# A change to a kernel

A Trainium2 kernel in Tile. Each change is traced through the code before it is run; then its result is given, and at the end why.

## The inputs

From the reference program:

~~~python
D_MODEL = 1024
BATCH = 1
SEQ = 256
DEPTH = 2
CHUNK = 64
Q_BLOCK = 128
HEAD_DIM = 64
NEG_INF = -1e30
LN_EPS = 1e-5
RMS_EPS = 1e-6
MLA_HEADS = 8
MLA_Q_RANK = 384
MLA_KV_RANK = 256
MLA_NOPE = 64
MLA_ROPE = 32
MLA_V = 64
ROPE_THETA = 10000.0
SWA_HEADS = 8
SWA_KV_HEADS = 2
SWA_WINDOW = 128
SWA_LEFT_CHUNKS = SWA_WINDOW // CHUNK
FOX_HEADS = 8
CK_HEADS = 8
CK_LEFT_CHUNKS = 8
REL_MAX = 256
REL_TABLE = REL_MAX + CHUNK
D_FF = -(-8 * D_MODEL // (3 * 256)) * 256
DEEPNORM_ALPHA = (2 * DEPTH) ** 0.25
DEEPNORM_BETA = (8 * DEPTH) ** -0.25
AB_SPLITS = (MLA_Q_RANK, MLA_KV_RANK, MLA_ROPE, SWA_HEADS * HEAD_DIM, SWA_KV_HEADS * HEAD_DIM, SWA_KV_HEADS * HEAD_DIM)
CD_SPLITS = (FOX_HEADS * HEAD_DIM,) * 3 + (FOX_HEADS,) + (CK_HEADS * HEAD_DIM,) * 3
AB_MIX = MLA_HEADS * MLA_V + SWA_HEADS * HEAD_DIM
CD_MIX = (FOX_HEADS + CK_HEADS) * HEAD_DIM
DEPTH_2 = 1
HEAD_DIM_2 = 128
MOBA_HEADS = 6
MOBA_BLOCK = 256
MOBA_TOPK = 3
MOBA_QCHUNK = 32
GMLP_GROUPS = 6
def setup_inputs(seed=0):
    out = dict(first_inputs(seed))
    for name, value in second_inputs(seed + 1).items():
        if name != "x":
            out[name + "_2"] = value
    return out
def setup_inputs(seed=0):
    import zlib
    import numpy as np
    out = dict(_drawn_inputs(seed))
    spreads = {}
    factors = {'ab_q_norm': 8.0,
     'ab_kv_norm': 8.0,
     'ab_sinks': 8.0,
     'cd_rel_bias': 7.386,
     'mem_norm_g_2': 8.0,
     'gmlp_ln_g_2': 5.837,
     'b_spatial_2': 4.113}
    for name, (base, spread) in spreads.items():
        noise = np.random.default_rng([zlib.crc32(name.encode()), seed]).standard_normal(out[name].shape)
        drawn = base * np.exp(spread * noise) if base else spread * noise
        out[name] = jnp.asarray(drawn.astype(out[name].dtype))
    for name, factor in factors.items():
        out[name] = (out[name] * factor).astype(out[name].dtype)
    return out
~~~

## The kernel

This version passes the check below. Parts that the changes do not touch are left out, as marked.

~~~python
import bisect
import heapq
from contextlib import ExitStack, contextmanager
import numpy as np
import concourse.bass as bass
import concourse.tile as tile
from concourse import mybir
from concourse._compat import with_exitstack
F32 = mybir.dt.float32
F32R = mybir.dt.float32r
AF = mybir.ActivationFunctionType
OP = mybir.AluOpType
AX = mybir.AxisListType
D = 1024
S = 256
KT = D // 128
DFF = 2816
FT = DFF // 128
ALPHA = 4.0 ** 0.25
BIG = 1e30
HUGE = 3.0e38
MLA_SCALE = 96.0 ** -0.5
HD_SCALE = 64.0 ** -0.5
HD2_SCALE = 128.0 ** -0.5
CH = 1032
SLOTS = 26
FIRST = 24
WARM = 7
WSIZE = (1024 * 1440 + 384 * 768 + 256 * 1024 + 1024 * 1024 + 1024 * 3080 + 1024 * 1024
         + 2 * 3 * 1024 * DFF + 1024 * 9472 + 1024 * 1024 + 768 * 1024 * 2 + 512 * 1024 + 1024 * 1024
         + 2 * S * D)
def ar(a, n):
    return list(range(a, a + n))
class Order:
    SLACK = 600.0
    LAT = {("PE", "ACT"): 200.0, ("PE", "DVE"): 200.0, ("DVE", "ACT"): 130.0, ("ACT", "DVE"): 140.0,
           ("ACT", "PE"): 220.0 + SLACK, ("DVE", "PE"): 210.0 + SLACK, ("DVE", "POOL"): 200.0, ("POOL", "DVE"): 60.0, ("POOL", "PE"): 200.0,
           ("DVE", "DVE"): 130.0}
    TABLE = {AF.Silu: "silu", AF.Exp: "exp", AF.Tanh: "exp", AF.Ln: "ln"}
    DMA_LAT = 1900.0
    DMA_RATE = 340.0
    AHEAD = 16000.0
    PATIENCE = {"DVE": 150.0, "ACT": 400.0}
    RESERVE = {'a': 1, 's2': 6, 's1': 3, 'si': 1, 's12': 1, 'h': 3}
    class Eng:
        def __init__(self, order, name, real):
            self._o, self._n, self._r = order, name, real
        def __getattr__(self, m):
            return lambda *a, **k: self._o.add(self._n, self._r, m, a, k)
    def __init__(self, nc):
        self.ops, self.tiles, self.masks = [], {}, {}
        self.shift, self.pe, self.one = 0, [], None
        E = Order.Eng
        self.tensor, self.vector = E(self, "PE", nc.tensor), E(self, "DVE", nc.vector)
        self.scalar, self.gpsimd = E(self, "ACT", nc.scalar), E(self, "POOL", nc.gpsimd)
        self.sync = E(self, "SP", nc.sync)
    @contextmanager
    def bundle(self, cost):
        self.one = (cost, [])
        yield
        self.one = None
    def tile(self, pool, shape, dt, name, tag, bufs):
        t = pool.tile(shape, dt, name=name, tag=tag, bufs=bufs)
        f = int(np.prod(shape[1:]))
        psum = t.space == bass.MemoryType.PSUM
        self.tiles[t.tensor.name] = dict(tag=tag, bufs=bufs, f=f, psum=psum, w=[], r=[], users=set(), no=None)
        return t
    def region(self, ap, full):
        t = self.tiles.get(ap.tensor.name)
        if t is None:
            return None
        f = t["f"]
        step, num = ap.ap[0]
        p0, f0 = divmod(ap.offset, step)
        key = (f, p0, num, f0, tuple(ap.ap[1:])) if not full else (f,)
        m = self.masks.get(key)
        if m is None:
            if full:
                m = (1 << (4 * f)) - 1
            else:
                idx = np.array([f0])
                for st, n in ap.ap[1:]:
                    idx = (idx[:, None] + st * np.arange(n)[None, :]).reshape(-1)
                b = np.zeros(f, np.uint8)
                b[idx] = 1
                one = int.from_bytes(np.packbits(b, bitorder="little").tobytes(), "little")
                m = 0
                for q in range(p0 // 32, (p0 + num - 1) // 32 + 1):
                    m |= one << (q * f)
            self.masks[key] = m
        return t, m
    @staticmethod
    def cost(eng, m, a, k, aps):
        n = lambda ap: int(np.prod(ap.shape[1:]))
        if eng == "PE":
            if m == "transpose":
                return 109.0
            lhsT, rhs = a[1], a[2]
            cols, rows = n(lhsT), n(rhs)
            if lhsT.dtype == F32R:
                return max(rows, 128) * 0.4453 + 4.0
            return 4 * max(rows, 32) * 0.4219 + 2.0
        if m == "dma_start":
            return 60.0
        w = n(aps[0])
        half = 115.0 if aps[0].shape[0] <= 64 else 0.0
        psum = any(x.space == bass.MemoryType.PSUM for x in aps)
        if eng == "ACT":
            e = (51 if aps[1].space == bass.MemoryType.PSUM else 94) + 0.833 * w + half
            return e + 93 * (("accum_out" in k) + isinstance(k.get("bias"), bass.AP) + isinstance(k.get("scale"), bass.AP))
        if eng == "DVE":
            if m == "reciprocal":
                return 100.0
            if m in ("bn_stats", "tensor_reduce"):
                return 70 + 1.04 * n(a[1])
            ptrs = 65 * sum(1 for x in list(a[2:]) + list(k.values()) if isinstance(x, bass.AP) and n(x) == 1 and w > 2)
            if m == "tensor_tensor_reduce":
                return 69 + 1.04 * w
            if m in ("tensor_copy", "tensor_scalar") and not psum:
                return 65 + 0.52 * w + ptrs
            return 69 + 1.04 * w + ptrs + half
        if m == "tensor_tensor":
            return 460.0
        return 250.0
    def add(self, eng, real, m, a, k):
        ap_in = [x for x in list(a[1:]) + [v for kk, v in k.items() if kk not in ("out", "accum_out")]
                 if isinstance(x, bass.AP)]
        ap_out = [x for x in [a[0] if a else k["out"]] + ([k["accum_out"]] if "accum_out" in k else [])]
        if self.one and self.one[1]:
            o = self.one[1][0]
            assert o["eng"] == eng == "PE"
            o["calls"].append((real, m, a, k))
        else:
            o = dict(i=len(self.ops), eng=eng, calls=[(real, m, a, k)], deps=set(), tiles=set(),
                     prio=len(self.ops) + self.shift)
        for aps, wr in ((ap_in, False), (ap_out, True)):
            for ap in aps:
                full = ap.tensor.name in self.tiles and self.tiles[ap.tensor.name]["psum"] and eng != "PE"
                got = self.region(ap, full)
                if got is None:
# ... lines 141 to 151 left out
                else:
                    t["r"].append((o["i"], mask))
                t["users"].add(o["i"])
                o["tiles"].add(ap.tensor.name)
        o["deps"].discard(o["i"])
        if self.one:
            if self.one[1]:
                return
            self.one[1].append(o)
        o["cost"] = self.one[0] if self.one else self.cost(eng, m, a, k, ap_out + ap_in)
        if eng == "PE":
            self.pe.append((self.pe[-1][0] + o["cost"] if self.pe else o["cost"], o["i"]))
        if m == "dma_start":
            if not k.pop("early", False):
                j = bisect.bisect(self.pe, (self.pe[-1][0] - self.AHEAD if self.pe else 0.0, 0))
                if self.pe:
                    o["deps"].add(self.pe[max(j, min(FIRST, len(self.pe))) - 1][1])
            big = a[0] if a[0].tensor.name in self.tiles else a[1]
            o["bytes"] = int(np.prod(big.shape)) * 4
        self.ops.append(o)
    def issue(self):
        ops = self.ops
        left = [len(o["deps"]) for o in ops]
        users = [[] for _ in ops]
        for o in ops:
            for d in o["deps"]:
                users[d].append(o["i"])
        tags = {}
        order = {}
        for o in ops:
            for t in sorted(o["tiles"]):
                if t not in order:
                    order[t] = len(order)
        for t in sorted(order, key=order.get):
            d = self.tiles[t]
            g = tags.setdefault(d["tag"], dict(free=d["bufs"], seq=[], next=0, wait=[]))
            d["no"] = len(g["seq"])
            g["seq"].append(t)
            d["got"], d["left"] = False, len(d["users"])
        engs = ("PE", "DVE", "ACT", "POOL", "SP")
        ready = {e: [] for e in engs}
        free_at = {e: 0.0 for e in engs}
        unissued = [len(o["deps"]) for o in ops]
        due = [0.0] * len(ops)
        soon = {e: set() for e in engs}
        dma = 0.0
# ... lines 198 to 202 left out
        def need(o):
            want = {}
            for t in o["tiles"]:
                d = self.tiles[t]
                if not d["got"]:
                    want.setdefault(d["tag"], []).append(t)
            for tag, ts in want.items():
                g = tags[tag]
                r = self.RESERVE.get(tag)
                last = max(self.tiles[t]["no"] for t in ts)
                before = sum(1 for t in g["seq"][g["next"]:last] if not self.tiles[t]["got"] and t not in ts)
                if g["free"] < len(ts) + (min(before, r) if r is not None else (10 ** 6 if before else 0)):
                    return tag
            return want
        def wake(g):
            for e, it in g["wait"]:
                heapq.heappush(ready[e], it)
            g["wait"] = []
        while done < len(ops):
            for e in engs:
                if free_at[e] > now:
                    continue
                held = []
                while ready[e]:
                    it = heapq.heappop(ready[e])
                    o = ops[it[1]]
                    wait = self.PATIENCE.get(e)
                    if wait and any(ops[u]["prio"] < it[0] and now < due[u] < min(now + wait, now + o["cost"]) for u in soon[e]):
                        held.append(it)
                        continue
                    want = need(o)
                    if isinstance(want, str):
                        tags[want]["wait"].append((e, it))
                        continue
                    for tag, ts in want.items():
                        g = tags[tag]
                        g["free"] -= len(ts)
                        for t in ts:
                            self.tiles[t]["got"] = True
# ... lines 242 to 302 left out
                    for t in ops[i]["tiles"]:
# ... lines 304 to 313 left out
class Net:
    def __init__(self, tc, ctx, a):
# ... lines 316 to 318 left out
        P = lambda name, bufs, **k: ctx.enter_context(tc.tile_pool(name=name, bufs=bufs, **k))
        pools = {}
        def pool(name, bufs, **k):
            p = P(name, bufs, **k)
            return lambda shape, dt, tag, bufs=bufs: self.nc.tile(p, shape, dt, self.nm(tag), tag, bufs)
        self.rawp = pool("raw", 5)
        self.one = pool("one", 1)
# ... lines 326 to 333 left out
    def nm(self, s):
        self.n += 1
        return f"{s}{self.n}"
    def h(self, shape, dt=F32):
        return self.hp(shape, dt, tag="h")
    def small(self, *shape):
        return self.sp([128, *shape], F32, tag="s%d" % int(np.prod(shape)),
                            bufs={1: 8, 2: 16, 3: 2, 12: 2, 16: 2}[int(np.prod(shape))])
    def pg(self):
        return self.ps([128, 512], F32, tag="g", bufs=4)
    def pa(self):
        return self.ps([128, 512], F32, tag="a", bufs=4)
    def block(self, spec, nk, nc_, out=None, pool=None):
        nc = self.nc
        raw = self.raw(spec, nk, nc_, pool)
        if out is None:
            wh = self.hp([128, nk, nc_], F32R, tag="h")
            wl = self.hp([128, nk, nc_], F32R, tag="h")
        else:
            wh, wl = out
        nc.scalar.activation(wh, raw, AF.Copy)
        nc.vector.tensor_tensor(wl, raw, wh.bitcast(F32), op=OP.subtract)
        return wh, wl
    def raw(self, spec, nk, nc_, pool=None):
        nc = self.nc
        n = nk * nc_
        raw = pool([128, nk, nc_], F32, tag="h") if pool else self.rawp([128, nk, nc_], F32, tag="raw")
        src = self.a["wstream"][self.off:self.off + 128 * n].rearrange("(p n) -> p n", p=128)
        nc.sync.dma_start(raw.rearrange("p a b -> p (a b)"), src, early=True)
        self.off += 128 * n
        self.specs.append(spec)
        return raw
    def w(self, name, li, rows, cols, pool=None):
        n = len(cols)
        kc = max(1, CH // n)
        out = []
        for k0 in range(0, len(rows), kc):
            r = rows[k0:k0 + kc]
            wh, wl = self.block((name, li, r, cols), len(r), n, pool=pool)
            out += [(wh[:, i, :], wl[:, i, :]) for i in range(len(r))]
        return out
    def kt(self, n, base=0):
        return [ar(base + 128 * k, 128) for k in range(n)]
    def gx(self, out, x, w, first=True, last=True):
        mm = self.nc.tensor.matmul
        n = len(w)
        for i, ((xh, xl), (wh, wl)) in enumerate(zip(x, w)):
            mm(out, xh, wh, start=first and i == 0, stop=False)
            mm(out, xh, wl, start=False, stop=False)
            mm(out, xl, wh, start=False, stop=last and i == n - 1)
    def gw(self, out, x, w, c0, m=128):
        mm = self.nc.tensor.matmul
        n = len(w)
        for i, ((xh, xl), (wh, wl)) in enumerate(zip(x, w)):
            mm(out, wh[:, c0:c0 + m], xh, start=i == 0, stop=False)
            mm(out, wl[:, c0:c0 + m], xh, start=False, stop=False)
            mm(out, wh[:, c0:c0 + m], xl, start=False, stop=i == n - 1)
    def hilo(self, hi, lo, src, scale=None):
        if scale is None:
            self.nc.scalar.activation(hi, src, AF.Copy)
            self.nc.vector.tensor_tensor(lo, src, hi.bitcast(F32), op=OP.subtract)
        else:
            self.nc.scalar.activation(hi, src, AF.Copy, scale=scale)
            self.nc.vector.scalar_tensor_tensor(lo, src, scale, hi.bitcast(F32), op0=OP.mult, op1=OP.subtract)
    def tok(self, xk, t):
        return [(hi[:, t * 128:(t + 1) * 128], lo[:, t * 128:(t + 1) * 128]) for hi, lo in xk]
    def new_xT(self):
        t = self.one([128, 2, KT, S], F32R, tag="xT")
        return t, [(t[:, 0, k, :], t[:, 1, k, :]) for k in range(KT)]
    def to_xT(self, src, t, xt):
        nc = self.nc
        for hf in range(2):
            p = self.pa()
            for j in range(4):
                k = 4 * hf + j
                nc.tensor.transpose(p[:, j * 128:(j + 1) * 128], src[:, k * 128:(k + 1) * 128], self.ident)
            pv = p.rearrange("p (k n) -> p k n", k=4)
            self.hilo(xt(0, hf)[:, :, t * 128:(t + 1) * 128], xt(1, hf)[:, :, t * 128:(t + 1) * 128], pv)
    def bcast(self, name, n, off=0, tile_=None):
        if tile_ is None:
            tile_ = self.gbp([128, n], F32, tag="gb")
        src = self.a[name]
        self.nc.sync.dma_start(tile_, bass.AP(tensor=src.tensor, offset=src.offset + off, ap=[[0, 128], [1, n]]))
        return tile_
    def rstd(self, var, eps, scale=1.0, r=None):
        nc = self.nc
        v = self.small(1)
        nc.vector.tensor_scalar(v, var, scale, eps, op0=OP.mult, op1=OP.add)
        r = self.small(1) if r is None else r
        nc.gpsimd.tensor_tensor(r, v, self.mhalf, op=OP.pow)
        return r
    def resid_ln(self, t, banks, g, b, xt):
        nc, V = self.nc, self.nc.vector
# ... lines 427 to 437 left out
        V.scalar_tensor_tensor(x, y, r, b, op0=OP.mult, op1=OP.add)
        if xt is not None:
            self.to_xT(x, t, xt)
    def sumsq(self, src):
        ss = self.small(1)
        n = src.shape[-1]
        y = self.tmpp([128, D], F32, tag="y", bufs=1)
        self.nc.scalar.activation(y[:, :n], src, AF.Square, accum_out=ss)
        return ss
    def probs(self, L, exps, rs, nm, sign, blocks, es=None, lo=None):
        nc = self.nc
        src, L = L
        for c0, c1, t in exps:
            nc.scalar.activation(L[:, c0:c1], src[:, c0:c1], AF.Exp, bias=nm[:, t:t + 1], scale=sign,
                                 accum_out=rs[:, t:t + 1])
        if es is not None:
# ... lines 454 to 458 left out
        p = self.pa()
        n = len(blocks)
        for i, c in enumerate(blocks):
            nc.tensor.transpose(p[:, i * 128:(i + 1) * 128], L[:, c:c + 128], self.ident)
# ... lines 463 to 468 left out
        return pt
    def logits(self, qk, s):
        n = len(qk) - 1
        return ([(s[:, 0:128], q[:, 0:128], k[:, 0:128], i == 0, i == n) for i, (q, k) in enumerate(qk)]
                + [(s[:, 128:384], q[:, 128:256], k, i == 0, i == n) for i, (q, k) in enumerate(qk)])
    def mms(self, calls):
        for out, l, r, first, last in calls:
            self.nc.tensor.matmul(out, l, r, start=first, stop=last)
    def soft(self, s, bias, sign=-1.0, sink=None):
        nc, V = self.nc, self.nc.vector
        L = self.lp([128, 512], F32, tag="L")
        nm = self.small(2)
        red, init = (OP.min, HUGE) if sign < 0 else (OP.max, -HUGE)
        if sink is not None:
            init = sink[0]
        exps = [(0, 128, 0), (128, 384, 1)]
        for c0, c1, t in exps:
            V.tensor_tensor_reduce(L[:, c0:c1], s[:, c0:c1], bias[:, c0:c1], 1.0, init, op0=OP.add, op1=red,
                                   accum_out=nm[:, t:t + 1])
        if sign > 0:
            V.tensor_scalar(nm, nm, -1.0, None, op0=OP.mult)
        es = None
        if sink is not None:
            es = self.small(2)
            nc.scalar.activation(es, nm, AF.Exp, bias=sink[1], scale=1.0)
        rs = self.small(2)
        return self.probs((L, L), exps, rs, nm, sign, [0, 128, 256], es)
    def values(self, pt, v, out):
        return [(out, v[0], pt[:, 0:256], True, False), (out[:, 128:256], v[1], pt[:, 256:384], False, True)]
    def head(self, qk, bias, v, out, sign=-1.0, sink=None):
        s = self.pa()
        self.mms(self.logits(qk, s))
        self.mms(self.values(self.soft(s, bias, sign, sink), v, out))
    def head_pairs(self, pairs, sign=-1.0, rows=False):
        weave = lambda c: [x for ab in zip(*c) for x in ab]
        s = [[self.pa(), self.pa()] for _ in pairs]
        c = [[self.logits(qk[g], sp[g]) for g in range(2)] for (qk, _, _, _), sp in zip(pairs, s)]
        if rows:
            with self.nc.bundle(340.0 + sum((654.0 if len(qk[0]) == 1 else 180.0 * len(qk[0])) for qk, _, _, _ in pairs)):
                for x in c:
                    self.mms(weave(x))
        else:
            for x in c:
                self.mms(x[0])
                self.mms(x[1])
        pt = [[self.soft(sp[g], bias(g), sign, sink[g]) for g in range(2)] for (_, bias, _, sink), sp in zip(pairs, s)]
        po = [self.pa() for _ in pairs]
        with self.nc.bundle(350.0 + 654.0 * len(pairs)):
            for p, pts, (_, _, v, _) in zip(po, pt, pairs):
                self.mms(weave([self.values(pts[g], v[g], p[g * 64:g * 64 + 64, 0:256]) for g in range(2)]))
        return po
    def head_full(self, q, k, v, out, row):
        nc, V = self.nc, self.nc.vector
        s = self.pa()
        for t in range(2):
            c = slice(t * 128, (t + 1) * 128)
            self.gx(s[:, t * 256:(t + 1) * 256], [(q[0][:, c], q[1][:, c])], [k])
        nm = self.small(2)
        L = self.lp([128, 512], F32, tag="L")
        lo = self.lp([128, 512], F32R, tag="L")
        for t in range(2):
            V.tensor_tensor_reduce(L[:, t * 256:(t + 1) * 256], s[:, t * 256:(t + 1) * 256], row, 1.0, -HUGE,
                                   op0=OP.mult, op1=OP.max, accum_out=nm[:, t:t + 1])
        V.tensor_scalar(nm, nm, -1.0, None, op0=OP.mult)
        rs = self.small(2)
        pt = self.probs((L, L), [(0, 256, 0), (256, 512, 1)], rs, nm, 1.0, [0, 256, 128, 384], lo=lo)
        self.gw(out, [(pt[:, c:c + 256], lo[:, c:c + 256]) for c in (0, 256)], v, 0)
    def start(self):
        nc, one = self.nc, self.one
        T = lambda name, shape: one(shape, F32, name)
        xt, self.xT = self.new_xT()
        self.xt0 = xt
        self.w_first = []
        rows = self.kt(KT)
        cols = ar(0, 384) + ar(1312, 128)
        z = self.tmpp([128, 128], F32, tag="si")
        nc.vector.memset(z, 0.0)
# ... lines 546 to 549 left out
        for k in range(KT):
            hl = self.h([128, 2, 512], F32R)
            if k == 0:
                rx = self.raw(("xT", 0, rows[:1], None), 1, S, self.hp)[:, 0]
                rw = self.raw(("ab_w_in", 0, rows[:1], cols), 1, 512, self.hp)[:, 0]
            else:
                r = self.raw(("xw", 0, rows[k:k + 1], cols), 1, S + 512, self.hp)[:, 0]
                rx, rw = r[:, 0:S], r[:, S:]
            nc.scalar.activation(xt[:, 0, k, :], rx, AF.Copy)
# ... lines 559 to 564 left out
            nc.vector.tensor_tensor(xt[:, 1, k, :], rx, xt[:, 0, k, :].bitcast(F32), op=OP.subtract)
            w.append((hl[:, 0], hl[:, 1]))
        self.g1 = w
        self.ident = T("ident", [128, 128])
# ... lines 569 to 572 left out
    def mask(self, name):
        m = self.one([128, 384], F32, tag="mask")
        self.nc.sync.dma_start(m, self.a[name])
        return m
    def btile(self, name):
        b = self.one([128, 8, 384], F32, tag="B")
        self.nc.sync.dma_start(b, self.a[name])
        return b
    def rope(self, out, x, cos, sin):
        V = self.nc.vector
        n = x.shape[1]
        ab = self.lp([128, 2, n, 32], F32, tag="L")
        a, b = ab[:, 0], ab[:, 1]
        V.tensor_tensor(a, x, cos, op=OP.mult)
        V.tensor_tensor(b[:, :, 0:16], x[:, :, 16:32], sin[:, :, 0:16], op=OP.mult)
        V.tensor_tensor(b[:, :, 16:32], x[:, :, 0:16], sin[:, :, 16:32], op=OP.mult)
        V.tensor_tensor(out, a, b, op=OP.add)
    def norm_T(self, src, g, n, dst):
        nc, V = self.nc, self.nc.vector
        nk = n // 128
        tok = self.h([128, 2, n])
        for t in range(2):
            ss = self.sumsq(src[t])
            r = self.rstd(ss, 1e-6, 1.0 / n)
            V.scalar_tensor_tensor(tok[:, t, :], src[t], r, g, op0=OP.mult, op1=OP.mult)
        for t in range(2):
            p = self.pa()
# ... lines 600 to 603 left out
    def mixer_ab(self):
        nc, V, A = self.nc, self.nc.vector, self.nc.scalar
        a, xT = self.a, self.xT
        rows = self.kt(KT)
# ... lines 608 to 624 left out
        for t in range(2):
            self.gx(p2[t][:, 0:288], self.tok(xT, t), w)
        rq = self.one([128, 2, 4, 128], F32, tag="rope")
        rope_t = rq.rearrange("p t a (b c) -> p t (a b c)", c=32)
        nc.sync.dma_start(rope_t[:, :, 0:128], a["rope1"].rearrange("p (t n) -> p t n", t=2))
# ... lines 630 to 653 left out
        G = [slice(0, 64), slice(64, 128)]
        def swa(j):
            return ([[(qTs[r, j, :], kTs[r, :])] for r in G], lambda g: Bs[:, 4 * g + j, :],
                    [[vs[:, t, r] for t in range(2)] for r in G],
                    [(sk[:, 1, hh:hh + 1], sk[:, 0, hh:hh + 1]) for hh in (j, 4 + j)])
# ... lines 659 to 689 left out
        for j in range(2):
            src = p[64:96, 0:256][:, None, :].to_broadcast([32, 4, S])
            if j:
                V.tensor_copy(kTm[j][64:96], src)
            else:
                A.activation(kTm[j][64:96], src, AF.Copy)
        vm = self.h([128, 2, 512])
        w = self.w("ab_w_ukv", 0, self.kt(2), [c for hh in range(8) for c in ar(hh * 128 + 64, 64)])
# ... lines 698 to 712 left out
        def mla(j):
            hs = (2 * j, 2 * j + 1)
            return ([[(qTm[hh // 4][:, hh % 4, :], kTm[hh // 4][:, hh % 4, :])] for hh in hs], lambda g: mm_,
                    [[vm[:, t, hh * 64:hh * 64 + 64] for t in range(2)] for hh in hs], (None, None))
        for j0 in (0, 2):
            oT = self.h([128, 2, 2, S], F32R)
            for i, po in enumerate(self.head_pairs([mla(j0), mla(j0 + 1)])):
                self.hilo(oT[:, 0, i, :], oT[:, 1, i, :], po[:, 0:256])
                o.append((oT[:, 0, i, :], oT[:, 1, i, :]))
        krows = [ar(512 + 64 * j, 64) + ar(512 + 64 * (4 + j), 64) for j in range(4)] + self.kt(4)
        return o, krows
    def out_proj(self, name, li, o, krows, last_units, done, last_cols=(0, 512, 1024)):
        nk = len(o)
        cols = [(0, 512, 1024), last_cols]
        banks = [[(self.pg()[:, 0:c1 - c0], c0, c1) for c0, c1 in zip(c[:-1], c[1:])] for c in cols]
        def part(t, bank, j, w):
            p, c0, c1 = bank
            for i in range(2):
                wk = [(w[i][0][:, c0:c1], w[i][1][:, c0:c1])]
                self.gx(p, self.tok(o[j + i:j + i + 1], t), wk, j + i == 0, j + i == nk - 1)
        held = []
        for j in range(0, nk, 2):
# ... lines 735 to 739 left out
            else:
                held.append((j, w))
        for t in range(2):
            for bank in banks[t]:
                for j, w in held:
                    part(t, bank, j, w)
            done(t, [(p, slice(c0, c1)) for p, c0, c1 in banks[t]])
    def ln_tail(self, gname, bname, li, full, then=None):
        g = self.bcast(gname, D, li * D)
        b = self.bcast(bname, D, li * D)
        xt = None
        if full:
            tl, self.xT = self.new_xT()
            xt = lambda i, hf: tl[:, i, 4 * hf:4 * hf + 4, :]
        def done(t, banks):
            self.resid_ln(t, banks, g, b, xt)
            if then is not None:
                then(t)
        return done
    def ffn(self, li, nx, last_units, tail):
        nc, V, A = self.nc, self.nc.vector, self.nc.scalar
        xT, rows = self.xT, self.kt(KT)
        hid = [self.h([128, 2, 2, S], F32R) for _ in range(FT // 2)]
        ws = {}
        def load(f):
            b = []
            for k0 in (0, 4):
                wh, wl = self.block(("ffn", li, rows[k0:k0 + 4], f), 4, 256)
                b += [(wh[:, i, :], wl[:, i, :]) for i in range(4)]
            return b
        def split(f, src):
            hd = hid[f // 2]
            self.hilo(hd[:, 0, f % 2, :], hd[:, 1, f % 2, :], src)
        ws = [load(f) for f in range(nx)]
        ps = [self.pg() for f in range(nx)]
# ... lines 775 to 797 left out
    def mixer_cd(self):
        nc, V, A = self.nc, self.nc.vector, self.nc.scalar
        a, xT, rows = self.a, self.xT, self.kt(KT)
        vc, vf = (self.h([128, 2, 512]) for _ in range(2))
        zf = self.one([128, 2, 8], F32, tag="zf")
        allc = ar(2568, 512) + ar(1024, 512) + ar(1536, 8)
        ws = [self.w("cd_w_in", 0, rows, allc[g * 258:(g + 1) * 258]) for g in range(4)]
        for t in range(2):
            for g in range(4):
                p = self.pg()
                self.gx(p[:, 0:258], self.tok(xT, t), ws[g])
                for dst, lo, hi in ((vc[:, t, :], 0, 512), (vf[:, t, :], 512, 1024), (zf[:, t, :], 1024, 1032)):
                    c0, c1 = max(lo, g * 258), min(hi, (g + 1) * 258)
                    if c0 < c1:
                        A.activation(dst[:, c0 - lo:c1 - lo], p[:, c0 - g * 258:c1 - g * 258], AF.Copy)
        bf = self.one([128, 8], F32, tag="bf")
        self.bcast("cd_b_forget", 8, tile_=bf)
        V.tensor_tensor(zf, zf, bf[:, None, :].to_broadcast([128, 2, 8]), op=OP.add)
        az, ls = self.small(2, 8), self.small(2, 8)
        V.scalar_tensor_tensor(az, zf, -1.0, zf, op0=OP.mult, op1=OP.max)
        A.activation(az, az, AF.Exp, scale=-1.0)
        A.activation(az, az, AF.Ln, bias=1.0, scale=1.0)
        V.scalar_tensor_tensor(ls, zf, 0.0, az, op0=OP.min, op1=OP.subtract)
        tri = self.h([128, S])
        nc.sync.dma_start(tri, a["tri"])
        p = self.pa()
        nc.tensor.matmul(p[:, 0:8], tri[:, 0:128], ls[:, 0, :], start=True, stop=True)
        nc.tensor.matmul(p[:, 8:16], tri[:, 128:256], ls[:, 0, :], start=True, stop=False)
        nc.tensor.matmul(p[:, 8:16], tri[:, 0:128], ls[:, 1, :], start=False, stop=True)
        cum = self.lp([128, 2, 8, 32], F32, tag="L")
        V.tensor_copy(cum, p[:, 0:16].rearrange("p (t h) -> p t h", t=2)[:, :, :, None].to_broadcast([128, 2, 8, 32]))
        sel = self.one([128, 6], F32, "sel")
        nc.sync.dma_start(sel, a["row_sel"])
        sums = []
        for j in range(2):
            p = self.pa()
            for t in range(2):
                nc.tensor.transpose(p[:, t * 128:(t + 1) * 128],
                                    cum[:, t, 4 * j:4 * j + 4, :].rearrange("p h n -> p (h n)"), self.ident)
            hl = self.h([128, 2, S], F32R)
            kq = self.h([128, 2, S], F32R)
            hi, lo = hl[:, 0, :], hl[:, 1, :]
            self.hilo(hi, lo, p[:, 0:256])
            for i in range(2):
                c = 3 * i
                y = self.tmpp([128, S], F32, tag="si")
                A.activation(y, hi.bitcast(F32), AF.Identity, scale=sel[:, c:c + 1], bias=sel[:, c + 2:c + 3])
                V.scalar_tensor_tensor(kq[:, i, :], lo.bitcast(F32), sel[:, c + 1:c + 2], y, op0=OP.mult, op1=OP.add)
            sums.append(kq)
        cm = self.mask("causal_mask")
        Bc = self.btile("ck_bias")
        o = []
        def pair(cq, ck, scale, j):
            out = []
            for c0, sc in ((cq, scale), (ck, None)):
                w = self.w("cd_w_in", 0, rows, ar(c0 + 128 * j, 256))
                p = self.pg()
                for i in range(2):
                    self.gw(p[:, i * 256:(i + 1) * 256], xT, w, i * 128)
                t = self.h([128, 2, 2, S], F32R)
                self.hilo(t[:, 0], t[:, 1], p.rearrange("p (a n) -> p a n", a=2), sc)
                out.append(t)
            return out
        def heads(j, fox, v, q, k):
            oT = self.h([128, 2, 2, S], F32R)
            def args(i):
                h0 = 2 * (j + i)
                qk = [[(q[r, a, i, :], k[r, b, i, :]) for a, b in ((0, 0), (1, 0), (0, 1))]
                      for r in (slice(0, 64), slice(64, 128))]
                if fox:
                    for g in range(2):
                        r = slice(64 * i + 32 * g, 64 * i + 32 * g + 32)
                        qk[g].append((sums[j // 2][r, 1, :], sums[j // 2][r, 0, :]))
                return (qk, lambda g: cm if fox else Bc[:, h0 + g, :],
                        [[v[:, t, hh * 64:hh * 64 + 64] for t in range(2)] for hh in (h0, h0 + 1)], (None, None))
            for i, po in enumerate(self.head_pairs([args(0), args(1)], sign=-1.0 if fox else 1.0, rows=True)):
                self.hilo(oT[:, 0, i, :], oT[:, 1, i, :], po[:, 0:256])
                o.append((oT[:, 0, i, :], oT[:, 1, i, :]))
        for fox, c0, v in ((False, 1544, vc), (True, 0, vf)):
            for j in (0, 2):
                qk = pair(c0, c0 + 512, -HD_SCALE if fox else HD_SCALE, j)
                heads(j, fox, v, *qk)
        krows = self.kt(4, 512) + self.kt(4)
        return o, krows
    def mem_prep(self):
        nc, V, A = self.nc, self.nc.vector, self.nc.scalar
        g = self.one([128, KT], F32, "gm")
        nc.sync.dma_start(g, self.a["mem_norm_g_t"])
        tl, self.mT = self.new_xT()
        for k0 in (0, 4):
            raw = self.raw(("memT", 0, self.kt(4, 128 * k0), None), 4, S)
            for k in range(4):
                hi, lo = tl[:, 0, k0 + k, :], tl[:, 1, k0 + k, :]
                A.activation(hi, raw[:, k, :], AF.Copy, scale=g[:, k0 + k:k0 + k + 1])
                V.scalar_tensor_tensor(lo, raw[:, k, :], g[:, k0 + k:k0 + k + 1], hi.bitcast(F32),
                                       op0=OP.mult, op1=OP.subtract)
        self.mr = []
        p = self.pa()
        for t in range(2):
            m = self.h([128, D])
            nc.sync.dma_start(m, self.a["mem_2"][t * 128:(t + 1) * 128, :])
            self.mr.append(self.rstd(self.sumsq(m), 1e-6, 1.0 / D, self.one([128, 1], F32, "mr%d" % t)))
            nc.tensor.transpose(p[:, t * 128:(t + 1) * 128], self.mr[t].to_broadcast([128, 128]), self.ident)
        self.mrow = self.one([128, S], F32, tag="B")
        V.tensor_copy(self.mrow, p[:, 0:256])
    def mem_kv(self):
        A, mT = self.nc.scalar, self.mT
        rows = self.kt(KT)
# ... lines 906 to 919 left out
    def norm2_prep(self):
        self.g2 = self.bcast("norm_g_2", D)
        self.xt2 = [[self.h([128, 4, S], F32R) for _ in range(2)] for _ in range(2)]
    def norm2(self, t):
        V = self.nc.vector
        ss = self.sumsq(self.res[:, t, :])
        r = self.rstd(ss, 1e-6, 1.0 / D)
        y = self.tmpp([128, D], F32, tag="y", bufs=1)
        V.scalar_tensor_tensor(y, self.res[:, t, :], r, self.g2, op0=OP.mult, op1=OP.mult)
        self.to_xT(y, t, lambda i, hf: self.xt2[i][hf])
    def block2(self, mk, mv):
        nc, V, A = self.nc, self.nc.vector, self.nc.scalar
        a, rows = self.a, self.kt(KT)
        xt = self.xt2
        xT = [(xt[0][k // 4][:, k % 4, :], xt[1][k // 4][:, k % 4, :]) for k in range(KT)]
        rope_t = self.one([128, 2, 2, 4, 32], F32, tag="rope")
        nc.sync.dma_start(rope_t.rearrange("p t a h c -> p (t a h c)"), a["rope2"])
        cm = self.mask_causal
        W2 = "w_in_2"
        qk = []
        for j in range(3):
            w = self.w(W2, 0, rows, ar(256 * j, 256) + ar(768 + 256 * j, 256))
# ... lines 942 to 951 left out
            for i in range(2):
# ... lines 953 to 957 left out
                A.activation(q[:, 2 * i:2 * i + 2, :], p.rearrange("p (a n) -> p a n", a=2), AF.Copy)
            qk.append(q)
        va = [self.h([128, 768]) for _ in range(2)]
        vb = self.one([128, 2, 768], F32, tag="xT")
        for g0 in range(3):
            lo = g0 * 512
            cols = [c for c in (ar(1536, 768) + ar(3840, 768))[lo:lo + 512]]
            w = self.w(W2, 0, rows, cols)
            for t in range(2):
                p = self.pg()
                self.gx(p, self.tok(xT, t), w)
                c0 = min(max(768 - lo, 0), 512)
                if c0:
                    A.activation(va[t][:, lo:lo + c0], p[:, 0:c0], AF.Copy)
# ... lines 972 to 974 left out
        def gated(po, c0, dst, hh):
            w = self.w(W2, 0, rows, ar(c0 + 128 * hh, 128))
            p = self.pg()
            self.gw(p[:, 0:256], xT, w, 0)
            th = self.tmpp([128, S], F32, tag="si")
            A.activation(th, p[:, 0:256], AF.Tanh, scale=0.5)
            V.scalar_tensor_tensor(th, th, 1.0, p[:, 0:256], op0=OP.add, op1=OP.mult)
            return th
        def finish(po, th, hi, lo):
            V.tensor_tensor(th, th, po, op=OP.mult)
            self.hilo(hi, lo, th)
        for hh in range(6):
            if hh % 2 == 0:
                oT = self.h([128, 2, 2, S], F32R)
            po = self.pa()[:, 0:256]
            q = qk[hh // 2]
            self.head([(q[:, hh % 2, :], q[:, 2 + hh % 2, :])], cm,
                      [va[t][:, hh * 128:(hh + 1) * 128] for t in range(2)], po)
            th = gated(po, 2304, None, hh)
            hi, lo = oT[:, 0, hh % 2, :], oT[:, 1, hh % 2, :]
            finish(po, th, hi, lo)
            oa.append((hi, lo))
        qc = [self.h([128, 4, S], F32R) for _ in range(2)]
        for j in (0, 2):
# ... lines 999 to 1022 left out
        for t in range(2):
# ... lines 1024 to 1030 left out
            V.tensor_tensor(vb[:, t, :], vb[:, t, :], gg, op=OP.mult)
        obt = self.one([128, 6, 2, S], F32R, tag="B")
        ob = []
        for g0 in range(6):
# ... lines 1035 to 1039 left out
            V.tensor_tensor(mx, p[:, 0:256].rearrange("p (t n) -> p t n", t=2),
                            bsp[:, g0, :][:, None, :].to_broadcast([128, 2, 128]), op=OP.add)
            mx = mx.rearrange("p t n -> p (t n)")
            w = self.w(W2, 0, rows, ar(3072 + 128 * g0, 128) + ar(4608 + 128 * g0, 128))
# ... lines 1044 to 1052 left out
            self.hilo(hi, lo, th)
            ob.append((hi, lo))
        tl, yT = self.new_xT()
        for f in range(KT):
# ... lines 1057 to 1061 left out
            self.gw(pc[:, 0:256], xT, w, 0)
            cols = ar(128 * f, 128)
            w = self.w("w_branch_c_2", 0, self.kt(4), cols)
            self.gw(pc[:, 256:512], oc, w, 0)
            w = self.w("w_branch_a_2", 0, self.kt(6), cols)
            self.gw(pb[:, 0:256], oa, w, 0)
            w = self.w("w_branch_b_2", 0, self.kt(6), cols)
            self.gw(pb[:, 256:512], ob, w, 0)
            th = self.lp([128, 512], F32, tag="L")
# ... lines 1071 to 1079 left out
        def done(t, banks):
            x = self.res[:, t, :]
            y, xg = self.tmpp([128, D], F32, tag="y", bufs=1), self.h([128, D])
            n = len(banks)
            ss = self.small(n)
            for i, (p, c) in enumerate(banks):
# ... lines 1086 to 1096 left out
            for hf, queue in enumerate((nc.scalar, nc.sync)):
                c = slice(hf * 512, (hf + 1) * 512)
                queue.dma_start(a["out"][t * 128:(t + 1) * 128, c], xg[:, c])
        self.out_proj("w_out_2", 0, yT, rows, 4, done, (0, 512, 768, 1024))
# ... lines 1101 to 1103 left out
        def dump():
            for t in range(2):
                nc.sync.dma_start(a["out"][t * 128:(t + 1) * 128, :], self.res[:, t, :])
# ... lines 1107 to 1117 left out
        def tail():
            self.mem_prep()
            self.norm2_prep()
            return self.ln_tail("ln2_g", "ln2_b", 1, False, None if stop == 4 else self.norm2)
# ... lines 1122 to 1127 left out
def consts():
    f = np.float32
    i = np.arange(128)
    q = np.arange(S)
    c = {}
    c["ident"] = np.eye(128, dtype=f)
    def tri_cols(m):
        return np.ascontiguousarray(np.concatenate([m[0:128, 0:128], m[128:256, :]], axis=-1))
    big = f(BIG)
    chunk = np.where(q[None, :] // 64 <= q[:, None] // 64, f(0), big).astype(f)
    c["mla_mask"] = tri_cols(chunk)
    c["causal_mask"] = tri_cols(np.where(q[None, :] <= q[:, None], f(0), big).astype(f))
    dq = q[:, None] - q[None, :]
    dc = q[:, None] // 64 - q[None, :] // 64
    ok = (dc >= 0) & (dc <= 2)
    b = [tri_cols(np.where(ok, f(2.0 ** -(h + 1)) * np.abs(dq).astype(f), big).astype(f)) for h in range(8)]
    c["swa_bias"] = np.ascontiguousarray(np.stack(b, 1))
    pos = np.arange(S, dtype=f)
    def rope(theta, rot):
        inv = (f(theta) ** (-np.arange(0, rot, 2, dtype=f) / f(rot))).astype(f)
        ang = pos[:, None] * inv[None, :]
        co, si = np.cos(ang), np.sin(ang)
        return np.concatenate([co, co], 1).astype(f), np.concatenate([-si, si], 1).astype(f)
    co, si = rope(10000.0, 32)
    s = f(-MLA_SCALE)
    r1 = np.stack([co * s, si * s, co, si], 1).reshape(2, 128, 128)
    c["rope1"] = np.ascontiguousarray(r1.transpose(1, 0, 2).reshape(128, 256)).astype(f)
    co, si = rope(500000.0, 32)
    s = f(-HD2_SCALE)
    r2 = np.stack([np.stack([x * s, x * s, x, x], 1) for x in (co, si)], 1)
    c["rope2"] = np.ascontiguousarray(r2.reshape(2, 128, 256).transpose(1, 0, 2).reshape(128, 512)).astype(f)
    sel = np.zeros((128, 6), f)
    sel[0::32, 0], sel[1::32, 1], sel[2::32, 2], sel[3::32, 2] = 1, 1, 1, 1
    sel[2::32, 3], sel[3::32, 4], sel[0::32, 5], sel[1::32, 5] = -1, -1, 1, 1
    c["row_sel"] = sel
    c["tri"] = np.ascontiguousarray(np.concatenate([(i[:, None] <= i[None, :]), np.ones((128, 128), bool)], 1).astype(f))
    ci = np.clip(dq, -63, 256) + 63
    ci = np.where(dc >= 0, ci, 320)
    c["_ck_idx"] = tri_cols(ci)
    return c
DIRECT = ["ab_q_norm", "ab_kv_norm", "ab_sinks", "cd_b_forget", "ln1_g", "ln1_b", "ln2_g", "ln2_b", "norm_g_2",
          "final_norm_g_2", "gmlp_ln_g_2"]
def layout(inputs):
    out = {k: v for k, v in consts().items() if k[0] != "_"}
    idx = consts()["_ck_idx"]
    for k in DIRECT:
        out[k] = np.ascontiguousarray(inputs[k]).reshape(-1)
    out["b_spatial_2"] = np.ascontiguousarray(inputs["b_spatial_2"]).reshape(-1)
    out["x"] = np.ascontiguousarray(inputs["x"][0])
    out["mem_2"] = np.ascontiguousarray(inputs["mem_2"][0])
    out["mem_norm_g_t"] = np.ascontiguousarray(np.asarray(inputs["mem_norm_g_2"]).reshape(KT, 128).T)
    rb = np.concatenate([inputs["cd_rel_bias"][0], np.full((1, 8), -BIG, np.float32)], 0)
    out["ck_bias"] = np.ascontiguousarray(rb[idx].transpose(0, 2, 1))
    out["w_spatial_t"] = np.ascontiguousarray(inputs["w_spatial_2"][0].transpose(2, 0, 1))
    return out
def pack(inputs, specs):
    parts = []
    for name, li, rows, cols in specs:
        r = np.asarray(rows)
        if name == "xT":
            blk = inputs["x"][0].T[r.reshape(-1)]
        elif name == "memT":
            blk = inputs["mem_2"][0].T[r.reshape(-1)]
        elif name == "xw":
            blk = np.concatenate([inputs["x"][0].T[r.reshape(-1)], inputs["ab_w_in"][li][r.reshape(-1)][:, np.asarray(cols)]], 1)
        elif name == "ffn":
            c = slice(cols * 128, cols * 128 + 128)
            blk = np.concatenate([inputs["ffn_w_gate"][li][r.reshape(-1), c], inputs["ffn_w_up"][li][r.reshape(-1), c]], 1)
        else:
            blk = inputs[name][li][r.reshape(-1)]
            if len(cols) != blk.shape[1] or cols[0]:
                blk = blk[:, np.asarray(cols)]
        blk = blk.reshape(len(rows), 128, -1).transpose(1, 0, 2)
        parts.append(np.ascontiguousarray(blk).reshape(-1))
    return np.concatenate(parts)
@with_exitstack
def emit(ctx, tc, aps, stop=99):
    net = Net(tc, ctx, aps)
    net.run(stop)
    net.nc.issue()
    return net.specs
def kernel(**inputs):
# ... lines 1210 to 1214 left out
    aps = {k: nc.dram_tensor(f"in_{k}_dram", v.shape, mybir.dt.from_np(v.dtype), kind="ExternalInput").ap()
           for k, v in arrays.items()}
    aps["wstream"] = nc.dram_tensor("in_wstream_dram", (WSIZE,), F32, kind="ExternalInput").ap()
    aps["out"] = nc.dram_tensor("out_0_dram", (S, D), F32, kind="ExternalOutput").ap()
# ... lines 1219 to 1225 left out
~~~

## The check

Each version is built for the chip and then run in the instruction-level simulator with its race detector on. The run must end, and the outputs must be finite and agree with the reference within bounds. A version can fail by a data race, a semaphore race, a deadlock, NaN or inf, wrong values, a read of memory that it has not written, or a refusal by the build. The simulator fills memory that was never written with NaN and refuses most reads of bytes that still belong to an earlier tile. Tile gives a tile its slot at its first write; tiles of one tag take their slots in the order in which the code first writes them, while other ready work may be reordered; a deadlock over slots is found when the kernel is built. The race detector takes semaphore waits and drains, with what follows from them, as order. Queue order serves between TensorE's matmuls and transposes, except in the row-tile case below; on another engine it does not order a compute instruction's write after an earlier compute instruction's read, whatever the distance. It also counts as data races, when nothing orders them, two engines on one PSUM bank and 32-partition quadrant, reads included; two matmuls from different row tiles of one tiling mode into one bank and quadrant; and two Pool instructions in which different Q7 cores both read or both write the same 16 partitions, the cores being counted from each operand's start partition. A wait on an engine's compute instruction covers its earlier compute instructions. Most reads of SBUF or PSUM bytes last written under another tensor's name are refused, padding included.

## Change 1, to the kernel above

~~~diff
--- before.py
+++ after.py
@@ -32,9 +32,8 @@
 def ar(a, n):
     return list(range(a, a + n))
 class Order:
-    SLACK = 600.0
-    LAT = {("PE", "ACT"): 200.0, ("PE", "DVE"): 200.0, ("DVE", "ACT"): 130.0, ("ACT", "DVE"): 140.0,
-           ("ACT", "PE"): 220.0 + SLACK, ("DVE", "PE"): 210.0 + SLACK, ("DVE", "POOL"): 200.0, ("POOL", "DVE"): 60.0, ("POOL", "PE"): 200.0,
+    LAT = {("PE", "ACT"): 260.0, ("PE", "DVE"): 200.0, ("DVE", "ACT"): 130.0, ("ACT", "DVE"): 140.0, ("ACT", "PE"): 280.0,
+           ("DVE", "PE"): 210.0, ("DVE", "POOL"): 200.0, ("POOL", "DVE"): 60.0, ("POOL", "PE"): 200.0,
            ("DVE", "DVE"): 130.0}
     TABLE = {AF.Silu: "silu", AF.Exp: "exp", AF.Tanh: "exp", AF.Ln: "ln"}
     DMA_LAT = 1900.0
@@ -98,8 +97,8 @@
             lhsT, rhs = a[1], a[2]
             cols, rows = n(lhsT), n(rhs)
             if lhsT.dtype == F32R:
-                return max(rows, 128) * 0.4453 + 4.0
-            return 4 * max(rows, 32) * 0.4219 + 2.0
+                return max(rows, min(cols, 128) * 2) * 0.4167 + 2.4 if rows > 8 else 107.0
+            return 4 * max(rows, 32) * 0.4167 * (0.6 if cols == 64 else 1.0)
         if m == "dma_start":
             return 60.0
         w = n(aps[0])
@@ -505,8 +504,10 @@
         c = [[self.logits(qk[g], sp[g]) for g in range(2)] for (qk, _, _, _), sp in zip(pairs, s)]
         if rows:
             with self.nc.bundle(340.0 + sum((654.0 if len(qk[0]) == 1 else 180.0 * len(qk[0])) for qk, _, _, _ in pairs)):
-                for x in c:
-                    self.mms(weave(x))
+                if len(pairs) == 1:
+                    self.mms(weave(c[0]))
+                else:
+                    self.mms(weave([weave(c[0]), weave([c[1][1], c[1][0]])]))
         else:
             for x in c:
                 self.mms(x[0])
@@ -826,7 +827,7 @@
         nc.tensor.matmul(p[:, 8:16], tri[:, 0:128], ls[:, 1, :], start=False, stop=True)
         cum = self.lp([128, 2, 8, 32], F32, tag="L")
         V.tensor_copy(cum, p[:, 0:16].rearrange("p (t h) -> p t h", t=2)[:, :, :, None].to_broadcast([128, 2, 8, 32]))
-        sel = self.one([128, 6], F32, "sel")
+        sel = self.one([128, 9], F32, "sel")
         nc.sync.dma_start(sel, a["row_sel"])
         sums = []
         for j in range(2):
@@ -835,10 +836,10 @@
                 nc.tensor.transpose(p[:, t * 128:(t + 1) * 128],
                                     cum[:, t, 4 * j:4 * j + 4, :].rearrange("p h n -> p (h n)"), self.ident)
             hl = self.h([128, 2, S], F32R)
-            kq = self.h([128, 2, S], F32R)
+            kq = self.h([128, 3, S], F32R)
             hi, lo = hl[:, 0, :], hl[:, 1, :]
             self.hilo(hi, lo, p[:, 0:256])
-            for i in range(2):
+            for i in range(3):
                 c = 3 * i
                 y = self.tmpp([128, S], F32, tag="si")
                 A.activation(y, hi.bitcast(F32), AF.Identity, scale=sel[:, c:c + 1], bias=sel[:, c + 2:c + 3])
@@ -866,8 +867,8 @@
                       for r in (slice(0, 64), slice(64, 128))]
                 if fox:
                     for g in range(2):
-                        r = slice(64 * i + 32 * g, 64 * i + 32 * g + 32)
-                        qk[g].append((sums[j // 2][r, 1, :], sums[j // 2][r, 0, :]))
+                        r = slice(64 * i, 64 * i + 64)
+                        qk[g].append((sums[j // 2][r, 1 + g, :], sums[j // 2][r, 0, :]))
                 return (qk, lambda g: cm if fox else Bc[:, h0 + g, :],
                         [[v[:, t, hh * 64:hh * 64 + 64] for t in range(2)] for hh in (h0, h0 + 1)], (None, None))
             for i, po in enumerate(self.head_pairs([args(0), args(1)], sign=-1.0 if fox else 1.0, rows=True)):
@@ -1156,9 +1157,11 @@
     s = f(-HD2_SCALE)
     r2 = np.stack([np.stack([x * s, x * s, x, x], 1) for x in (co, si)], 1)
     c["rope2"] = np.ascontiguousarray(r2.reshape(2, 128, 256).transpose(1, 0, 2).reshape(128, 512)).astype(f)
-    sel = np.zeros((128, 6), f)
+    sel = np.zeros((128, 9), f)
     sel[0::32, 0], sel[1::32, 1], sel[2::32, 2], sel[3::32, 2] = 1, 1, 1, 1
-    sel[2::32, 3], sel[3::32, 4], sel[0::32, 5], sel[1::32, 5] = -1, -1, 1, 1
+    for g in range(2):
+        r, m = 32 * g, 3 + 3 * g
+        sel[r + 2::64, m], sel[r + 3::64, m + 1], sel[r::64, m + 2], sel[r + 1::64, m + 2] = -1, -1, 1, 1
     c["row_sel"] = sel
     c["tri"] = np.ascontiguousarray(np.concatenate([(i[:, None] <= i[None, :]), np.ones((128, 128), bool)], 1).astype(f))
     ci = np.clip(dq, -63, 256) + 63
~~~

### Trace

1. The diff, hunk by hunk.
- `LAT`: `SLACK` removed, latencies changed; touches only the issue order chosen by `Order.issue`.
- `cost`: new PE estimates; issue order only.
- `head_pairs`, `rows` branch: the logits matmuls of two pairs are woven together; touches the four PSUM tiles `s` of tag `a` (`bufs=4`).
- `sel`: [128, 6] becomes [128, 9], pool `one`.
- `kq`: [128, 2, S] becomes [128, 3, S] F32R, tag `h`; the loop runs 3 trips.
- `args`: the forget-gate term uses 64 rows from `64 * i`, with `lhsT` plane `1 + g`.
- `consts`: `row_sel` has 9 columns.

2. Values. In `sums[j]`, the transpose of `cum[:, t, 4j:4j+4, :]` puts head h (0..3) on rows 32h..32h+31. Plane i uses `c = 3 * i`: value = hi·sel[c] + lo·sel[c+1] + sel[c+2].
Plane 0, per 32-row block: row 0 hi, row 1 lo, rows 2 and 3 equal 1, the rest 0.
Plane 1 (g=0, r=0, m=3): rows 2, 66 hold -hi; rows 3, 67 hold -lo; rows 0, 1, 64, 65 hold 1; rows 32..63 and 96..127 are 0.
Plane 2 (g=1, r=32, m=6): the same on rows 32..35 and 96..99, zero elsewhere. The highest column is m+2 = 8, inside 9.
For pair i, head g, rows 64i..64i+63: only block 64i+32g is non-zero in `lhsT`, so the sum is cum_k - cum_q of head 2i+g, as with the 32-row slice. The zero rows multiply finite plane-0 values. All three planes are written on 128 partitions by `scalar_tensor_tensor(kq[:, i, :], ...)` before the read. The values agree.

3. Space. `kq` is 3·256·4 = 3072 bytes per partition. Tag `h` already holds [128, 2, 512] F32R = 4096 bytes, so the slot does not grow, and the count of `h` tiles is the same. `sel` grows by 12 bytes. Tag `si` gets one more short-lived `y` per j, each released after its `scalar_tensor_tensor`. Operand starts are partitions 0 and 64 with 64 rows, the same form as the q·k operands. Nothing here is refused.

4. The weave. `heads` always passes two pairs, so the `else` line runs. For fox each head has 4 terms, n = 3, 8 calls per list: calls 0..3 into `s[:, 0:128]`, calls 4..7 into `s[:, 128:384]`. Name the tiles s00, s01, s10, s11 (pair, g). `weave(c[0])` gives s00[0], s01[0], s00[1], ...; the second gives s11[0], s10[0], s11[1], .... The outer weave gives per step k: s00[k], s11[k], s01[k], s10[k]. All lists have equal length, so `zip` drops nothing. Per bank the order stays 0..7. Call 4 has `start=True` after call 3 closed the first group, so clearing the bank's written-bits loses no partial sum. Each tile is its own bank, so other tiles' `start` flags do not touch it. Four tiles of tag `a` were already taken in one bundle before the change, which equals `bufs=4`.

5. Row tiles per bank, non-fox (3 terms, `fox` False). Head g uses `slice(0, 64)` or `slice(64, 128)` for all calls. Each bank sees one row tile only: s00 and s10 rows 0..63, s01 and s11 rows 64..127. No conflict on this path.

6. Row tiles per bank, fox. Terms 0..2 use rows 64g..64g+63. Term 3 now uses `r = slice(64 * i, 64 * i + 64)`.
- s00 (i=0, g=0): q·k rows 0..63, sums rows 0..63. One row tile.
- s01 (i=0, g=1): q·k rows 64..127, sums rows 0..63. Two row tiles.
- s10 (i=1, g=0): q·k rows 0..63, sums rows 64..127. Two row tiles.
- s11 (i=1, g=1): both rows 64..127. One row tile.
Before the change term 3 had 32 rows, a different tiling from the 64-row q·k calls, so the detector's rule on row tiles "of one tiling mode" did not pair them. Now s01[2] (K=64 at row 64, M=128, out `s[:, 0:128]`) and s01[3] (K=64 at row 0, M=128, same out) have the same tile shape, different row tiles, the same bank and all four quadrants. s01[3] and s01[4], s01[6] and s01[7] are such pairs as well, and likewise in s10.

7. Does anything order s01[2] before s01[3]? Between them stand s10[2], s00[3], s11[3], all matmuls of 64-row tiling on the same queue. The check takes queue order between TensorE's matmuls and transposes "except in the row-tile case below", and distance does not count. The Trainium skill, page "PSUM — Partial Sum Buffer", says different row tiles cannot access one bank at the same time, that software has to synchronise them, and that such a pair was measured to raise the collision error. `mms` issues plain `matmul` calls with no semaphore or drain, and Tile gives two TensorE instructions queue order only. A wait on s01[3] for its operand `sums` is a wait on VectorE's write of `kq`, made far earlier than s01[2], and does not cover that matmul. The slot wait for s01 falls on its first write, s01[0]. No printed line orders the pair, so it is a bank conflict across row tiles, met at the first fox call, j = 0, and again at j = 2.

8. The schedule changes. `bundle` gathers the 32 matmuls in one entry's `calls` list, so `LAT` and `cost` move the bundle as a whole; the emitting lines of `issue` and the dependency lines of `add` are left out. A new order could change which tiles hold slots of `a`, `h` or `si`. `need` grants a tile only when `g["free"]` covers it, and `RESERVE` is unchanged, so the emitted order respects slot counts. A slot deadlock cannot be fully excluded from the printed lines, but none is shown. Data dependencies are still traced by Tile in the emitted order.

9. Remaining neighbours. The extra `A.activation(y, ...)` and `scalar_tensor_tensor` start at partition 0 on all operands, write a fresh `y` and a new plane of `kq`, and read `hi`, `lo` written by `hilo`. The `values` bundle and `po` are not altered. The `rows=False` path for layer one only sees the new timing.

10. Weighing. Values, space and first writes close. The conflict in s01 and s10 follows from the slices alone and holds on every schedule, so it ranks above a possible slot deadlock from the new timing, which would surface at build but has no printed support. The remaining doubt is whether a wait made for another reason covers the pair. The forecast is a data race: matmuls from 64-row tiles at rows 0 and 64 into one PSUM bank in the fox logits.

Verdict before the run: it fails with a data race (chance of passing: 17 in 100).

### Result

The version failed with a data race.

~~~text
PsumBankConflict: PSUM bank conflict (core 0): PE WRITE(a754_837) and the earlier PE WRITE(a754_837) both use PSUM bank 0, partitions 0-31, and nothing orders them: the earlier instruction is PE instruction #2493 and engine PE is only synchronized with PE instructions through #2464. PSUM collision: two Tensor Engine matmuls from different row tiles (stationary operands at SBUF partitions 64 and 0, tiling mode 64x128) write the same PSUM bank quadrant (partitions 0-127 and 0-127) without ordering. The PE array runs different row tiles of one tiling mode concurrently; on trn2 this is NRT error 1004 (PSUM_COLLISION) at 4 or more fp32 columns per matmul and silently wrong sums at 1-2 columns.
Prior Instruction I-5258 :  PE Matmult out=[dt.float32@a754_837_set:[[512, 128], [1, 128]]] in=[dt.float32r@h751_834_set+66048:[[1024, 64], [1, 128]], dt.float32r@h743_826_set+65536:[[1024, 64], [1, 128]]] start_tensor_calc=False stop_tensor_calc=False tile_size=(64, 128) tile_position=(64, 0) 
Current Instruction I-5262 :  PE Matmult out=[dt.float32@a754_837_set:[[512, 128], [1, 128]]] in=[dt.float32r@h630_713_set:[[768, 64], [1, 128]], dt.float32r@h630_713_set+512:[[768, 64], [1, 128]]] start_tensor_calc=False stop_tensor_calc=True tile_size=(64, 128) tile_position=(0, 0) 
~~~

## Trying a fix

Steps 6 and 7 found this. Bank a754_837 fits s01: I-5258 reads h751/h743 at position (64, 0), I-5262 reads h630, stride 768, hence `kq`, at (0, 0). To share the row tile of the q·k calls at 64 rows, term 3 must use rows `64 * g`; permuting forget columns puts head 2i+g at 64g+32i, keeping 64-row tiles.

~~~diff
--- before.py
+++ after.py
@@ -20,4 +20,5 @@
 BIG = 1e30
 HUGE = 3.0e38
+FOX_ORDER = [0, 2, 1, 3, 4, 6, 5, 7]
 MLA_SCALE = 96.0 ** -0.5
 HD_SCALE = 64.0 ** -0.5
@@ -802,5 +803,5 @@
         vc, vf = (self.h([128, 2, 512]) for _ in range(2))
         zf = self.one([128, 2, 8], F32, tag="zf")
-        allc = ar(2568, 512) + ar(1024, 512) + ar(1536, 8)
+        allc = ar(2568, 512) + ar(1024, 512) + [1536 + h for h in FOX_ORDER]
         ws = [self.w("cd_w_in", 0, rows, allc[g * 258:(g + 1) * 258]) for g in range(4)]
         for t in range(2):
@@ -868,6 +869,6 @@
                 if fox:
                     for g in range(2):
-                        r = slice(64 * i, 64 * i + 64)
-                        qk[g].append((sums[j // 2][r, 1 + g, :], sums[j // 2][r, 0, :]))
+                        r = slice(64 * g, 64 * g + 64)
+                        qk[g].append((sums[j // 2][r, 1 + i, :], sums[j // 2][r, 0, :]))
                 return (qk, lambda g: cm if fox else Bc[:, h0 + g, :],
                         [[v[:, t, hh * 64:hh * 64 + 64] for t in range(2)] for hh in (h0, h0 + 1)], (None, None))
@@ -1176,4 +1177,5 @@
     for k in DIRECT:
         out[k] = np.ascontiguousarray(inputs[k]).reshape(-1)
+    out["cd_b_forget"] = out["cd_b_forget"][FOX_ORDER]
     out["b_spatial_2"] = np.ascontiguousarray(inputs["b_spatial_2"]).reshape(-1)
     out["x"] = np.ascontiguousarray(inputs["x"][0])
~~~

Every logits bank now sees only rows 64g..64g+63. Weights and bias share one head order; plane 1 + i is non-zero on blocks 64g+32i, so each head keeps its own sum. Tile counts and sizes stay as in the failing version. What remains is a fault hidden behind the first, such as a use of the bias in left-out lines. That seems less likely than a pass. Chance of passing: 87 in 100.

The patched version passed the check.

The run confirms that the patched version builds, ends and agrees with the reference; it was not run on a chip. The patch cures the fault and gives up nothing of the change: weave, 64-row terms and three planes stay. No hunk was tested alone. The forecast's "Every logits bank now sees only rows 64g..64g+63" holds for `heads` and for the slices `G` in `swa`, not for every caller: `mla` passes `qTm[hh // 4][:, hh % 4, :]`, unsliced in partitions.

## Why change 1 failed

The rule that decides the case, from the check and from the Trainium skill, page "PSUM — Partial Sum Buffer": different row tiles of one tiling mode must not write one bank and quadrant unordered, and TensorE queue order does not cover them. Before the change the forget-gate term had 32 rows, another tiling mode, which the check does not pair with 64-row tiles. A chip is exposed too: the skill measured error 1004 at 4 or more fp32 columns, and these matmuls write 128 or 256.

The trace in hindsight. Steps 6 and 7 decided it and hold: the slices put two row tiles into one bank, and the matmuls between them bring no wait. Step 8 rested on the left-out lines of `issue` and `add`, and said so; step 7 assumed that no wait arises there. The first result settles both doubts for the failing version: the build found no slot deadlock, and PE was synchronized only through #2464 against the earlier instruction #2493. The twin conflict in s10 was not reported, the run stopping first; the patched version gives both tiles one row tile each. The values of step 2 were never compared in the failing version; the patched version agrees with the reference, with its heads in another row order.

To carry over. When a change alters the row count or the SBUF start partition of a matmul's operands, list tile size and start partition of every matmul writing that PSUM bank. Two matmuls of one tiling mode but different row tiles that write one bank and quadrant are not ordered by the TensorE queue: give them one row tile, separate banks, or a wait.
